# RG-LRU tail rescheduled across the input-projection steps, with its sums of squares pre-added on the Vector engine

A Trainium2 kernel in raw Bass, reviewed for correctness before it was run.

## The reference

~~~python
import jax, jax.numpy as jnp
from jax import lax
import numpy as np
D_MODEL = 1024
BATCH = 1
SEQ = 512
DEPTH = 1
ATTN_HEADS = 8
HEAD_DIM = 64
ATTN_WIDTH = ATTN_HEADS * HEAD_DIM
ROT_DIM = HEAD_DIM // 4
ROPE_THETA = 500000.0
DILATED_PATTERNS = ((128, 1), (512, 4), (2048, 16))
Q_BLOCK = 128
LRU_WIDTH = D_MODEL - ATTN_WIDTH
LRU_BLOCKS = 8
LRU_BLOCK = LRU_WIDTH // LRU_BLOCKS
CONV_WIDTH = 4
LRU_C = 8.0
IN_WIDTH = 3 * ATTN_WIDTH + 2 * LRU_WIDTH
D_FF = 4 * D_MODEL
EPS = 1e-6
kernel_name = "hymba_style_rglru_dilated_attn_block"
def rms_norm(x, g):
    xf = x.astype(jnp.float32)
    y = xf * lax.rsqrt(jnp.mean(xf * xf, axis=-1, keepdims=True) + EPS)
    return (y * g.astype(jnp.float32)).astype(x.dtype)
def partial_rope(x, cos, sin):
    half = ROT_DIM // 2
    xf = x.astype(jnp.float32)
    x1 = xf[..., :half]
    x2 = xf[..., half:ROT_DIM]
    c = cos[None, :, None, :]
    s = sin[None, :, None, :]
    out = jnp.concatenate([x1 * c - x2 * s, x2 * c + x1 * s, xf[..., ROT_DIM:]], axis=-1)
    return out.astype(x.dtype)
def dilated_attention(q, k, v):
    B, S, H, Dh = q.shape
    scale = HEAD_DIM ** -0.5
    n_blocks = S // Q_BLOCK
    def one_block(start):
        qb = lax.dynamic_slice_in_dim(q, start, Q_BLOCK, axis=1)
        t = start + jnp.arange(Q_BLOCK)
        outs, lses = [], []
        for w, d in DILATED_PATTERNS:
            offs = jnp.arange(w // d + 1) * d
            idx = t[:, None] - offs[None, :]
            valid = idx >= 0
            idx = jnp.maximum(idx, 0)
            kg = jnp.take(k, idx, axis=1)
            vg = jnp.take(v, idx, axis=1)
            s = jnp.einsum('bqhd,bqnhd->bhqn', qb, kg,
                           preferred_element_type=jnp.float32) * scale
            s = jnp.where(valid[None, None], s, -jnp.inf)
            lse = jax.nn.logsumexp(s, axis=-1)
            p = jnp.exp(s - lse[..., None])
            o = jnp.einsum('bhqn,bqnhd->bqhd', p, vg.astype(jnp.float32))
            outs.append(o)
            lses.append(lse)
        alpha = jax.nn.softmax(jnp.stack(lses, axis=0), axis=0)
        alpha = jnp.transpose(alpha, (0, 1, 3, 2))[..., None]
        out = jnp.sum(alpha * jnp.stack(outs, axis=0), axis=0)
        return out.astype(q.dtype)
    starts = jnp.arange(n_blocks) * Q_BLOCK
    blocks = lax.map(one_block, starts)
    return jnp.transpose(blocks, (1, 0, 2, 3, 4)).reshape(B, S, H, Dh)
def _lin_comb(left, right):
    a1, b1 = left
    a2, b2 = right
    return a1 * a2, a2 * b1 + b2
def rg_lru_branch(xb, gate_in, conv_w, conv_b, w_r, b_r, w_i, b_i, lam):
    B, S, _ = xb.shape
    xp = jnp.pad(xb, ((0, 0), (CONV_WIDTH - 1, 0), (0, 0)))
    xc = conv_b + sum(xp[:, j:j + S] * conv_w[j] for j in range(CONV_WIDTH))
    xf = xc.astype(jnp.float32)
    xblk = xf.reshape(B, S, LRU_BLOCKS, LRU_BLOCK)
    r = jax.nn.sigmoid(jnp.einsum('bsnc,ncd->bsnd', xblk, w_r.astype(jnp.float32))
                       + b_r.astype(jnp.float32)).reshape(B, S, LRU_WIDTH)
    i = jax.nn.sigmoid(jnp.einsum('bsnc,ncd->bsnd', xblk, w_i.astype(jnp.float32))
                       + b_i.astype(jnp.float32)).reshape(B, S, LRU_WIDTH)
    log_a = -LRU_C * r * jax.nn.softplus(-lam.astype(jnp.float32))
    a = jnp.exp(log_a)
    bx = jnp.sqrt(-jnp.expm1(2.0 * log_a)) * (i * xf)
    _, h = lax.associative_scan(_lin_comb, (a, bx), axis=1)
    y = jax.nn.gelu(gate_in.astype(jnp.float32)) * h
    return y.astype(xb.dtype)
def setup_inputs(seed: int = 0) -> dict:
    key = jax.random.key(seed)
    ks = jax.random.split(key, 20)
    f32 = jnp.float32
    nrm = lambda k, shape, scale: jax.random.normal(k, shape, f32) * scale
    gain = lambda k, shape: 1.0 + 0.02 * jax.random.normal(k, shape, f32)
    x = jax.random.normal(ks[0], (BATCH, SEQ, D_MODEL), f32)
    u = jax.random.uniform(ks[9], (DEPTH, LRU_WIDTH), f32, 0.9, 0.999)
    a0 = u ** (1.0 / LRU_C)
    lru_lambda = jnp.log(a0) - jnp.log1p(-a0)
    return {
        "x": x,
        "norm1_g": gain(ks[1], (DEPTH, D_MODEL)),
        "w_in": nrm(ks[2], (DEPTH, D_MODEL, IN_WIDTH), D_MODEL ** -0.5),
        "conv_w": nrm(ks[3], (DEPTH, CONV_WIDTH, LRU_WIDTH), CONV_WIDTH ** -0.5),
        "conv_b": nrm(ks[4], (DEPTH, LRU_WIDTH), 0.02),
        "w_rgate": nrm(ks[5], (DEPTH, LRU_BLOCKS, LRU_BLOCK, LRU_BLOCK), LRU_BLOCK ** -0.5),
        "b_rgate": nrm(ks[6], (DEPTH, LRU_BLOCKS, LRU_BLOCK), 0.02),
        "w_igate": nrm(ks[7], (DEPTH, LRU_BLOCKS, LRU_BLOCK, LRU_BLOCK), LRU_BLOCK ** -0.5),
        "b_igate": nrm(ks[8], (DEPTH, LRU_BLOCKS, LRU_BLOCK), 0.02),
        "lru_lambda": lru_lambda,
        "attn_out_g": gain(ks[10], (DEPTH, ATTN_WIDTH)),
        "lru_out_g": gain(ks[11], (DEPTH, LRU_WIDTH)),
        "w_out": nrm(ks[12], (DEPTH, D_MODEL, D_MODEL), D_MODEL ** -0.5),
        "norm2_g": gain(ks[13], (DEPTH, D_MODEL)),
        "w_mlp_up": nrm(ks[14], (DEPTH, D_MODEL, D_FF), D_MODEL ** -0.5),
        "w_mlp_down": nrm(ks[15], (DEPTH, D_FF, D_MODEL), D_FF ** -0.5),
        "final_g": gain(ks[16], (D_MODEL,)),
    }
def reference(x, norm1_g, w_in, conv_w, conv_b, w_rgate, b_rgate, w_igate, b_igate,
              lru_lambda, attn_out_g, lru_out_g, w_out, norm2_g, w_mlp_up, w_mlp_down,
              final_g):
    B, S, _ = x.shape
    pos = jnp.arange(S, dtype=jnp.float32)
    inv_freq = ROPE_THETA ** (-jnp.arange(0, ROT_DIM, 2, dtype=jnp.float32) / ROT_DIM)
    ang = pos[:, None] * inv_freq[None, :]
    cos, sin = jnp.cos(ang), jnp.sin(ang)
    splits = [ATTN_WIDTH, 2 * ATTN_WIDTH, 3 * ATTN_WIDTH, 3 * ATTN_WIDTH + LRU_WIDTH]
    h = x
    for l in range(DEPTH):
        u = rms_norm(h, norm1_g[l])
        z = u @ w_in[l]
        q, k, v, xl, gl = jnp.split(z, splits, axis=-1)
        q = partial_rope(q.reshape(B, S, ATTN_HEADS, HEAD_DIM), cos, sin)
        k = partial_rope(k.reshape(B, S, ATTN_HEADS, HEAD_DIM), cos, sin)
        v = v.reshape(B, S, ATTN_HEADS, HEAD_DIM)
        attn = dilated_attention(q, k, v).reshape(B, S, ATTN_WIDTH)
        lru = rg_lru_branch(xl, gl, conv_w[l], conv_b[l], w_rgate[l], b_rgate[l],
                            w_igate[l], b_igate[l], lru_lambda[l])
        mixed = jnp.concatenate([rms_norm(attn, attn_out_g[l]),
                                 rms_norm(lru, lru_out_g[l])], axis=-1)
        h = h + mixed @ w_out[l]
        u = rms_norm(h, norm2_g[l])
        f = jnp.square(jax.nn.relu(u @ w_mlp_up[l]))
        h = h + f @ w_mlp_down[l]
    return rms_norm(h, final_g)
_drawn_inputs = setup_inputs
def setup_inputs(seed=0):
    import zlib
    import numpy as np
    out = dict(_drawn_inputs(seed))
    spreads = {}
    factors = {'b_rgate': 8.0,
     'b_igate': 8.0,
     'attn_out_g': 5.121,
     'lru_out_g': 5.056,
     'norm2_g': 3.597,
     'final_g': 2.856}
    for name, (base, spread) in spreads.items():
        noise = np.random.default_rng([zlib.crc32(name.encode()), seed]).standard_normal(out[name].shape)
        drawn = base * np.exp(spread * noise) if base else spread * noise
        out[name] = __import__('jax').numpy.asarray(drawn.astype(out[name].dtype))
    for name, factor in factors.items():
        out[name] = (out[name] * factor).astype(out[name].dtype)
    return out
~~~

## The kernel before

This version passed the check below.

Parts that the change does not touch are left out, as marked.

~~~python
import concourse.bass as bass
from concourse import mybir
from contextlib import ExitStack
SEQ, D_MODEL, D_FF = 512, 1024, 4096
HEADS, HEAD_DIM, ROT = 8, 64, 16
WIDTH = HEADS * HEAD_DIM
CONV_WIDTH = 4
EPS = 1e-6
P = 128
COLS = 512
TILES = SEQ // P
KB = D_MODEL // P
CB = WIDTH // P
UNIT_KB = 2
PANEL_UNITS = KB // UNIT_KB
RAW = 4
RING = 6
MLP_RING = 8
GROUP_FF = 1024
GROUPS = D_FF // GROUP_FF
PARAM_ROWS = CONV_WIDTH * CB + 5 * CB
MASKED = -1e30
IN_PANELS = [("q", 0), ("xl", 3), ("gl", 4), ("k", 1), ("v", 2)]
IN_UNITS = PANEL_UNITS * len(IN_PANELS)
IN_STEPS = TILES * len(IN_PANELS)
OUT_UNITS = 2 * PANEL_UNITS
MIX_UNITS = IN_UNITS + OUT_UNITS
GROUP_UNITS = 4 * PANEL_UNITS
GROUP_STEPS = 8
ITEMS = HEADS * TILES
BANKS = 4
def layer_kernel(nc, x, norm1_g, w_in, conv_w, conv_b, w_rgate, b_rgate, w_igate, b_igate, lru_lambda,
# ... lines 33 to 35 left out
    ALU, ACT, AX = mybir.AluOpType, mybir.ActivationFunctionType, mybir.AxisListType
# ... lines 37 to 41 left out
    with ctx:
        def sb(name, shape, dt=f32, stack=ctx):
            return stack.enter_context(nc.sbuf_tensor(name, shape, dt))
        def sem(name):
            return ctx.enter_context(nc.semaphore(name))
# ... lines 47 to 54 left out
        ident = sb("ident", [P, P])
        ones = sb("ones", [P, 1])
        minus_half = sb("minus_half", [P, TILES])
        bias8 = sb("bias8", [P, SEQ])
# ... lines 59 to 68 left out
        rstd = sb("rstd", [P, 5, TILES])
        lru_sq = sb("lru_sq", [P, TILES])
        neg_max = sb("neg_max", [P, ITEMS])
        denom = sb("denom", [P, ITEMS])
# ... lines 73 to 78 left out
        gelu_g = sb("gelu_g", [P, CB, SEQ], stack=first)
        conv_in = sb("conv_in", [P, CB, SEQ + CONV_WIDTH - 1], stack=first)
        first.close()
        lru_hi = sb("lru_hi", [P, CB, SEQ], f32r, stack=mixer)
# ... lines 83 to 105 left out
        ps = [ctx.enter_context(nc.psum_tensor(f"ps{2 * n}{2 * n + 1}", [P, 2 * COLS], f32)) for n in range(4)]
        def bank(b, cols=COLS):
            return ps[b // 2][:, (b % 2) * COLS:(b % 2) * COLS + cols]
        x_in = [sem(f"x_in{t}") for t in range(TILES)]
        raw_in = [sem(f"raw_in{s}") for s in range(RAW)]
        gain1_in, gain2_in, final_gain_in = sem("gain1_in"), sem("gain2_in"), sem("final_gain_in")
        tables_in, param_in, gate_w_in = sem("tables_in"), sem("param_in"), sem("gate_w_in")
        out_stored = [sem(f"out_stored{b}") for b in range(2)]
        pool_step, consts_ready, gate_w_clear = sem("pool_step"), sem("consts_ready"), sem("gate_w_clear")
        hi_done, lo_done, unit_used = sem("hi_done"), sem("lo_done"), sem("unit_used")
        step_done, in_evac, out_evac = sem("step_done"), sem("in_evac"), sem("out_evac")
        sq_done, rstd_ready = sem("sq_done"), sem("rstd_ready")
        row_normed, rows_turned = sem("row_normed"), sem("rows_turned")
        u_hi_done, u_ready = sem("u_hi_done"), sem("u_ready")
        dve_step, params_turned, params_ready, decay_ready = sem("dve_step"), sem("params_turned"), sem("params_ready"), sem("decay_ready")
        exp_lam = sem("exp_lam")
        roped, qk_turned, qk_evac = sem("roped"), sem("qk_turned"), sem("qk_evac")
        conv_done, gates_done, sig_done = sem("conv_done"), sem("gates_done"), sem("sig_done")
        a_done, tanh_done, a_sq_done, ix_done = sem("a_done"), sem("tanh_done"), sem("a_sq_done"), sem("ix_done")
        root_arg, root_done, y_done = sem("root_arg"), sem("root_done"), sem("y_done")
        y_sq_done, lru_hi_done, lru_ready = sem("y_sq_done"), sem("lru_hi_done"), sem("lru_ready")
        lru_sum_done, lru_sum_read, lru_rstd = sem("lru_sum_done"), sem("lru_sum_read"), sem("lru_rstd")
        scores_done, max_done, exp_done = sem("scores_done"), sem("max_done"), sem("exp_done")
        prob_turned, even_evac, odd_evac, pv_done = sem("prob_turned"), sem("even_evac"), sem("odd_evac"), sem("pv_done")
        att_out, att_sq, att_gained, att_turned = sem("att_out"), sem("att_sq"), sem("att_gained"), sem("att_turned")
        att_hi_done, att_ready, att_rstd = sem("att_hi_done"), sem("att_ready"), sem("att_rstd")
        sq2_done, rstd2_ready, row2_normed, rows2_turned = sem("sq2_done"), sem("rstd2_ready"), sem("row2_normed"), sem("rows2_turned")
        u2_hi_done, u2_ready = sem("u2_hi_done"), sem("u2_ready")
        up_done, up_free, down_done, down_free = sem("up_done"), sem("up_free"), sem("down_done"), sem("down_free")
        relu_done, squared, f_hi_done, f_ready = sem("relu_done"), sem("squared"), sem("f_hi_done"), sem("f_ready")
        mlp_unit_used = sem("mlp_unit_used")
        sq3_done, rstd3_ready, final_normed = sem("sq3_done"), sem("rstd3_ready"), sem("final_normed")
        def slot_of(n):
            if n < MIX_UNITS:
                return n % RING
            m = (n - MIX_UNITS) % MLP_RING
            return RING + m if m < 2 else (MIX_UNITS + m - MLP_RING) % RING
        def wait_unit_released(eng, n):
            if n < IN_UNITS:
                panel, q = divmod(n, PANEL_UNITS)
                if q == PANEL_UNITS - 1:
# ... lines 147 to 235 left out
        def _(pool):
# ... lines 237 to 242 left out
            then(pool.affine_select(out=ident[:, :], in_=ident[:, :], compare_op=ALU.not_equal, fill=1.0, base=0,
                                    pattern=[[-1, P]], channel_multiplier=1))
            then(pool.memset(ones[:, :], 1.0))
            then(pool.memset(minus_half[:, :], -0.5))
            then(pool.memset(prob_t[:, :, :], 0.0))
            pool.memset(conv_in[:, :, 0:CONV_WIDTH - 1], 0.0).then_inc(consts_ready, 1)
            def inverse_rms(kind, t, n, total, done):
                width = D_MODEL if kind in (N1, N2, FIN) else WIDTH
                then(pool.tensor_scalar(mean_sq[:, kind, t:t + n], total, 1.0 / width, EPS, ALU.mult, ALU.add))
                pool.tensor_tensor(rstd[:, kind, t:t + n], mean_sq[:, kind, t:t + n], minus_half[:, 0:n], ALU.pow)\
                    .then_inc(done, 1)
            def add_halves(kind, t):
                then(pool.tensor_tensor(sum_sq[:, kind, t:t + 1], sum_sq[:, kind, t:t + 1],
                                        sum_sq[:, kind, TILES + t:TILES + t + 1], ALU.add))
            def rope_tile(r):
                t = r % TILES
# ... lines 259 to 268 left out
                pool.tensor_tensor(z[:, :, 0:half], rope_tmp[:, 0, :, 0:half], rope_tmp[:, 1, :, 0:half], ALU.subtract)
                then(pool.tensor_tensor(z[:, :, half:ROT], rope_tmp[:, 0, :, half:ROT], rope_tmp[:, 1, :, half:ROT], ALU.add))
                pool.tensor_copy(z[:, 0:1, 0:1], z[:, 0:1, 0:1]).then_inc(roped, 1)
            for t in range(TILES):
# ... lines 273 to 281 left out
            for r in range(2 * TILES):
                rope_tile(r)
            pool.wait_ge(lru_sum_read, 1)
            inverse_rms(LRU, 0, TILES, lru_sq[:, :], lru_rstd)
            for t in range(TILES):
                pool.wait_ge(att_sq, t + 1)
# ... lines 288 to 299 left out
        def _(pe):
# ... lines 301 to 312 left out
            def turn_rows(src, pair, t, done):
                for kb in range(KB):
                    last = pe.transpose(ps[pair][:, kb * P:(kb + 1) * P], src[:, t % 2, kb * P:(kb + 1) * P], ident[:, :])
                last.then_inc(done, 1)
            def turn_qk(r):
                pe.wait_ge(roped, r + 1)
                if r >= 2:
                    pe.wait_ge(qk_evac, r - 1)
                for c in range(CB):
                    last = pe.transpose(bank(6 + r % 2)[:, c * P:(c + 1) * P], prob[:, r % 3, c * P:(c + 1) * P], ident[:, :])
                last.then_inc(qk_turned, 1)
            def gates(c):
                pe.wait_ge(conv_done, c + 1)
                if c == 0:
                    pe.wait_ge(gate_w_in, 64)
                else:
                    pe.wait_ge(sig_done, 2 * c)
                pe.matmul(bank(2), gate_w[:, 0, c, :], hidden[:, c, :], start=True, stop=True)
                pe.matmul(bank(3), gate_w[:, 1, c, :], hidden[:, c, :], start=True, stop=True).then_inc(gates_done, 1)
            def lru_sums():
                pe.wait_ge(qk_evac, 2 * TILES)
                for c in range(CB):
                    pe.wait_ge(y_sq_done, c + 1)
                    for t in range(TILES):
                        last = pe.matmul(bank(7)[:, c * TILES + t:c * TILES + t + 1], conv_in[:, c, t * P:(t + 1) * P],
                                         ones[:, :], start=True, stop=True)
                last.then_inc(lru_sum_done, 1)
            def scores(i):
                t, h = divmod(i, HEADS)
                e, n = h % 2 * HEAD_DIM, (t + 1) * P
                if h == 0:
                    pe.wait_ge(qk_evac, TILES + t + 1)
                if i >= 2:
                    pe.wait_ge(max_done, i - 1)
                pe.matmul(bank(2 + i % 2, n), qT[e:e + HEAD_DIM, h // 2, t * P:(t + 1) * P],
                          kT[e:e + HEAD_DIM, h // 2, 0:n], start=True, stop=True).then_inc(scores_done, 1)
            def turn_probs(i):
                pe.wait_ge(exp_done, i + 1)
                for kt in range(i // HEADS + 1):
                    last = pe.transpose(bank(4 + i % 2)[:, kt * P:(kt + 1) * P], prob[:, i % 3, kt * P:(kt + 1) * P], ident[:, :])
                last.then_inc(prob_turned, 1)
            def weighted_values(i):
                t, h = divmod(i, HEADS)
                pe.wait_ge(odd_evac if i % 2 else even_evac, i // 2 + 1)
                if i == 0:
                    pe.wait_ge(in_evac, IN_STEPS - TILES + 1)
                if h == 0 and t:
                    pe.wait_ge(in_evac, IN_STEPS - TILES + t + 1)
                if h == 0 and t == 1:
                    pe.wait_ge(lru_sum_read, 1)
                if h == 0 and t >= 2:
                    pe.wait_ge(att_ready, t - 1)
                for kt in range(t + 1):
                    last = pe.matmul(bank(6 + t % 2)[:, h * HEAD_DIM:(h + 1) * HEAD_DIM],
                                     prob_t[:, i % 2, kt * P:(kt + 1) * P],
                                     values[:, kt, h * HEAD_DIM:(h + 1) * HEAD_DIM], start=(kt == 0), stop=(kt == t))
                last.then_inc(pv_done, 1)
            def turn_att(t):
                pe.wait_ge(att_gained, t + 1)
                for c in range(CB):
                    last = pe.transpose(bank(6 + t % 2)[:, c * P:(c + 1) * P], att[:, 1, c * P:(c + 1) * P], ident[:, :])
                last.then_inc(att_turned, 1)
            def attention_hook(k):
                if 1 <= k <= ITEMS:
                    scores(k - 1)
                if 3 <= k <= ITEMS + 2:
# ... lines 379 to 390 left out
            for panel, (what, _) in enumerate(IN_PANELS):
                for m in range(TILES):
# ... lines 393 to 397 left out
                    for kb in range(KB):
# ... lines 399 to 402 left out
                        if what in ("xl", "gl"):
                            last = channel_major(bank(s % 2), kb, m, n, k, kb == 0, kb == KB - 1)
                        else:
                            last = token_major(bank(s % 2), u_hi, u_lo, kb, m, n, k, kb == 0, kb == KB - 1)
                        if kb == KB - 1:
                            last.then_inc(step_done, 1)
# ... lines 409 to 411 left out
                            continue
                        if what == "q" and q == 1 and m < TILES - 1:
                            turn_rows1(m + 1)
                        if what == "q" and m == 1 and q == 3:
                            pe.wait_ge(param_in, 96)
                            pe.transpose(bank(7)[:, 0:PARAM_ROWS], param_rows[:, :],
                                         ident[0:PARAM_ROWS, 0:PARAM_ROWS]).then_inc(params_turned, 1)
                        if what == "xl" and q == 0:
                            turn_qk(m)
                        if what == "xl" and q == 0 and m >= 2:
                            gates(m - 2)
                        if what == "xl" and q == 3 and m == 3:
                            gates(2)
                        if what == "gl" and q == 3 and m == 0:
                            gates(3)
                        if what == "k" and q == 2 and m >= 1:
                            turn_qk(TILES + m - 1)
                        if what == "v":
                            if m == 0 and q == 1:
                                turn_qk(2 * TILES - 1)
                            if m == 0 and q == 3:
                                lru_sums()
                            attention_hook(4 * m + q)
            for hf in range(2):
                for t in range(TILES):
                    r = TILES * hf + t
                    if r < 2:
                        pe.wait_ge(in_evac, IN_STEPS - 1 + r)
                    else:
                        pe.wait_ge(out_evac, r - 1)
                    if r == 0:
                        pe.wait_ge(lru_ready, CB)
                    for kb in range(CB):
                        q, k = divmod(kb, UNIT_KB)
                        n = IN_UNITS + 2 * hf + q
                        if t == 0 and k == 0:
                            pe.wait_ge(lo_done, n + 1)
                        last = token_major(bank(r % 2), lru_hi, lru_lo, kb, t, n, k, kb == 0, kb == CB - 1)
                        if kb == CB - 1:
                            last.then_inc(step_done, 1)
                        elif t == TILES - 1 and k == UNIT_KB - 1:
# ... lines 453 to 455 left out
            for t in range(TILES):
                pe.wait_ge(att_ready, t + 1)
                for hf in range(2):
                    r = 8 + 2 * t + hf
                    pe.wait_ge(out_evac, r - 1)
                    for kb in range(CB):
                        q, k = divmod(kb, UNIT_KB)
                        n = IN_UNITS + 4 + 2 * hf + q
                        if t == 0 and k == 0:
                            pe.wait_ge(lo_done, n + 1)
                        last = token_major(bank(r % 2), att_hi, att_lo, kb, t, n, k, kb == 0, kb == CB - 1)
                        if kb == CB - 1:
                            last.then_inc(step_done, 1)
# ... lines 469 to 478 left out
            with pe.Fori(0, GROUPS) as i:
                for j in range(4):
                    for m in range(TILES):
                        step = TILES * (j % 2) + m
                        pe.wait_ge(up_free if j < 2 else down_free, 8 * i + step + 1)
                        dst = bank((0 if j < 2 else BANKS) + step % BANKS)
                        for kb in range(KB):
                            q, k = divmod(kb, UNIT_KB)
# ... lines 487 to 500 left out
        def _(act):
            act.dma_start(gain[:, :], norm1_g[0:1, :].to_broadcast([P, D_MODEL])).then_inc(gain1_in, 16)
            def split_hi(n):
                act.wait_ge(raw_in[n % RAW], 16 * (n // RAW + 1))
                wait_split_slot(act, n)
# ... lines 506 to 516 left out
            def evacuate(s):
# ... lines 518 to 525 left out
                elif what == "xl":
                    if m == 0:
                        act.wait_ge(consts_ready, 1)
                    dst = conv_in[:, m, CONV_WIDTH - 1:]
                elif what == "gl":
                    dst = gelu_g[:, m, :]
                else:
                    if m == 0:
                        act.wait_ge(root_arg, CB)
                    dst = values[:, m, :]
                act.activation(dst, bank(s % 2), ACT.Gelu_apprx_tanh if what == "gl" else ACT.Copy).then_inc(in_evac, 1)
            def sigmoids(c):
                act.wait_ge(gates_done, c + 1)
                if c == 0:
                    act.wait_ge(params_ready, 1)
                act.activation(gate_r[:, c, :], bank(2), ACT.Sigmoid, bias=params[:, 24 + c:25 + c]).then_inc(sig_done, 1)
                act.activation(gate_in[:, c, :], bank(3), ACT.Sigmoid, bias=params[:, 28 + c:29 + c]).then_inc(sig_done, 1)
            def decays(c):
                act.wait_ge(sig_done, 2 * c + 2)
                act.activation(decay_a[:, c, :], gate_r[:, c, :], ACT.Exp, scale=decay[:, 0, c:c + 1]).then_inc(a_done, 1)
                act.activation(gate_r[:, c, :], gate_r[:, c, :], ACT.Tanh, scale=decay[:, 1, c:c + 1]).then_inc(tanh_done, 1)
            def roots(c):
                act.wait_ge(root_arg, c + 1)
                act.activation(conv_in[:, c, 0:SEQ], conv_in[:, c, 0:SEQ], ACT.Sqrt).then_inc(root_done, 1)
            def lru_output(c):
                act.wait_ge(y_done, c + 1)
                act.activation(conv_in[:, c, 0:SEQ], hidden[:, c, :], ACT.Square).then_inc(y_sq_done, 1)
            def lru_output_hi(c):
                act.wait_ge(y_done, CB)
                act.activation(lru_hi[:, c, :], hidden[:, c, :], ACT.Copy, scale=params[:, 32 + c:33 + c]).then_inc(lru_hi_done, 1)
            def exponentials(i):
                n = (i // HEADS + 1) * P
# ... lines 558 to 560 left out
            def attention_hook(k):
# ... lines 562 to 564 left out
                if 0 <= i < ITEMS and i % 2 == 0:
                    n = (i // HEADS + 1) * P
                    act.wait_ge(prob_turned, i + 1)
                    if i >= 2:
                        act.wait_ge(pv_done, i - 1)
                    act.activation(prob_t[:, 0, 0:n], bank(4, n), ACT.Copy).then_inc(even_evac, 1)
                if k >= 12 and (k - 12) % HEADS == 0 and (k - 12) // HEADS < TILES:
                    t = (k - 12) // HEADS
# ... lines 573 to 576 left out
                if k >= 15 and (k - 15) % HEADS == 0 and (k - 15) // HEADS < TILES:
                    t = (k - 15) // HEADS
                    act.wait_ge(att_turned, t + 1)
                    act.activation(att_hi[:, :, t * P:(t + 1) * P], bank(6 + t % 2).rearrange("p (c s) -> p c s", s=P),
                                   ACT.Copy).then_inc(att_hi_done, 1)
            def row_sum2(t, hf):
                act.wait_ge(out_evac, 8 + 2 * t + hf + 1)
                if t:
                    act.wait_ge(sq2_done, 2 * t + hf - 1)
                act.activation(prob_t[:, hf, :], xs[:, t, hf * COLS:(hf + 1) * COLS], ACT.Square,
                               accum_out=sum_sq[:, N2, TILES * hf + t:TILES * hf + t + 1]).then_inc(sq2_done, 1)
            row_sum1(0)
            split_hi(0)
            u_hi_tile(0, rows_turned, u_hi_done)
            split_hi(1)
            row_sum1(1)
            split_hi(2)
            split_hi(3)
            u_hi_tile(1, rows_turned, u_hi_done)
            row_sum1(2)
            row_sum1(3)
            for s in range(IN_STEPS):
                panel, m = divmod(s, TILES)
                n = PANEL_UNITS * (panel + 1)
                if m == 0:
                    split_hi(n)
                if m == 1:
                    split_hi(n + 1)
                if m == 3:
                    split_hi(n + 2)
                    split_hi(n + 3)
                if s == 8:
                    sigmoids(3)
                if panel == 4:
                    for q in range(4):
                        attention_hook(4 * m + q)
                if s in (1, 2):
                    u_hi_tile(s + 1, rows_turned, u_hi_done)
                evacuate(s)
                if s == 2:
                    act.wait_ge(params_ready, 1)
                    act.activation(small[:, 0, :], params[:, 20:24], ACT.Abs).then_inc(exp_lam, 1)
                    act.wait_ge(exp_lam, 1)
                    act.activation(small[:, 1, :], small[:, 0, :], ACT.Exp, scale=-1.0).then_inc(exp_lam, 1)
                if 5 <= s <= 7:
                    sigmoids(s - 5)
                if s == 11:
                    act.wait_ge(decay_ready, 1)
                    for c in range(CB):
                        decays(c)
                if s == 12:
                    for c in range(CB):
                        roots(c)
                if s in (13, 14):
                    lru_output(2 * s - 26)
                    lru_output(2 * s - 25)
                if s == 15:
                    for c in range(CB):
                        lru_output_hi(c)
            for r in range(8):
                n = IN_UNITS + 4
                if r == 0:
                    split_hi(n)
                if r == 2:
                    split_hi(n + 1)
                if r == 5:
                    split_hi(n + 2)
                if r == 6:
                    split_hi(n + 3)
                attention_hook(16 + 2 * r)
                attention_hook(17 + 2 * r)
            for r in range(8):
                attention_hook(32 + 2 * r)
                attention_hook(33 + 2 * r)
                if r == 1:
                    act.wait_ge(pv_done, ITEMS)
                if r % 2 and r < 7:
                    row_sum2(r // 2, 0)
                    row_sum2(r // 2, 1)
                if 2 <= r < 6:
                    split_hi(MIX_UNITS + r - 2)
                if r in (4, 6):
                    u_hi_tile(r // 2 - 2, rows2_turned, u2_hi_done)
# ... lines 660 to 669 left out
            def activate(i, u):
                act.wait_ge(up_done, 8 * i + u + 1)
                if not (isinstance(i, int) and 8 * i + u - 1 <= 0):
                    act.wait_ge(squared, 8 * i + u - 1)
                act.activation(relu[:, u % 2, :], bank(u % BANKS), ACT.Relu).then_inc(up_free, 1)
                act.wait_ge(up_free, 8 * i + u + 1 + BANKS)
                act.activation(f_hi[:, u, :], relu[:, u % 2, :], ACT.Square).then_inc(f_hi_done, 1)
            def to_up1(i, first):
                for m in range(TILES):
                    if first:
                        split_hi(MIX_UNITS + PANEL_UNITS + m)
                    else:
                        split_hi_mlp(i, 1, m)
                    activate(i, m)
            def to_down(i):
# ... lines 685 to 687 left out
                for m in range(TILES):
                    split_hi_mlp(i, 3, m)
            to_up1(0, True)
            with act.Fori(0, GROUPS - 1) as i:
                to_down(i)
# ... lines 693 to 706 left out
        def _(dve):
# ... lines 708 to 727 left out
            def softplus():
                lam, e, z, z2, poly, rl = params[:, 20:24], small[:, 1, :], small[:, 2, :], small[:, 3, :], small[:, 4, :], small[:, 5, :]
                then(dve.tensor_scalar(z, e, 2.0, None, ALU.add))
                then(dve.reciprocal(z, z))
                then(dve.tensor_tensor(z, z, e, ALU.mult))
                then(dve.tensor_tensor(z2, z, z, ALU.mult))
                then(dve.tensor_scalar(poly, z2, 1.0 / 19, None, ALU.mult))
                for k in range(8, 0, -1):
                    then(dve.scalar_tensor_tensor(poly, poly, 1.0 / (2 * k + 1), z2, ALU.add, ALU.mult))
                then(dve.scalar_tensor_tensor(poly, poly, 1.0, z, ALU.add, ALU.mult))
                then(dve.tensor_scalar(rl, lam, -1.0, 0.0, ALU.mult, ALU.max))
                then(dve.scalar_tensor_tensor(poly, poly, 2.0, rl, ALU.mult, ALU.add))
                dve.tensor_scalar(decay[:, 0, :], poly, -8.0, None, ALU.mult)
                then(dve.tensor_scalar(decay[:, 1, :], poly, 8.0, None, ALU.mult))
                dve.tensor_scalar(small[:, 6, :], poly, 1.0, None, ALU.mult).then_inc(decay_ready, 1)
            def evacuate_qk(r):
                dve.wait_ge(qk_turned, r + 1)
                t = r % TILES
                dst = qT if r < TILES else kT
                dve.tensor_copy(dst[:, :, t * P:(t + 1) * P], bank(6 + r % 2).rearrange("p (c s) -> p c s", s=P)).then_inc(qk_evac, 1)
            def conv(c):
                dve.wait_ge(in_evac, TILES + c + 1)
                then(dve.tensor_scalar(hidden[:, c, :], conv_in[:, c, 0:SEQ], params[:, c:c + 1], params[:, 16 + c:17 + c],
                                       ALU.mult, ALU.add))
                for j in range(1, CONV_WIDTH):
                    ins = dve.scalar_tensor_tensor(hidden[:, c, :], conv_in[:, c, j:j + SEQ], params[:, j * CB + c:j * CB + c + 1],
                                                   hidden[:, c, :], ALU.mult, ALU.add)
                    if j < CONV_WIDTH - 1:
                        then(ins)
                ins.then_inc(conv_done, 1)
            def root_argument(c):
                dve.wait_ge(a_done, c + 1)
                dve.tensor_tensor(conv_in[:, c, 0:SEQ], decay_a[:, c, :], decay_a[:, c, :], ALU.mult).then_inc(a_sq_done, 1)
                dve.wait_ge(a_sq_done, c + 1)
                dve.wait_ge(tanh_done, c + 1)
                dve.scalar_tensor_tensor(conv_in[:, c, 0:SEQ], conv_in[:, c, 0:SEQ], 1.0, gate_r[:, c, :], ALU.add, ALU.mult)\
                   .then_inc(root_arg, 1)
            def gated_input(c):
                dve.wait_ge(sig_done, 2 * c + 2)
                dve.tensor_tensor(gate_in[:, c, :], gate_in[:, c, :], hidden[:, c, :], ALU.mult).then_inc(ix_done, 1)
            def recurrence(c):
                dve.wait_ge(root_done, c + 1)
                dve.wait_ge(ix_done, c + 1)
                then(dve.tensor_tensor(gate_in[:, c, :], gate_in[:, c, :], conv_in[:, c, 0:SEQ], ALU.mult))
                then(dve.tensor_tensor_scan(hidden[:, c, :], decay_a[:, c, :], gate_in[:, c, :], 0.0, ALU.mult, ALU.add))
                dve.tensor_tensor(hidden[:, c, :], hidden[:, c, :], gelu_g[:, c, :], ALU.mult).then_inc(y_done, 1)
            def lru_output_lo(c):
                dve.wait_ge(lru_hi_done, c + 1)
                dve.scalar_tensor_tensor(lru_lo[:, c, :], hidden[:, c, :], params[:, 32 + c:33 + c],
                                         lru_hi[:, c, :].bitcast(f32), ALU.mult, ALU.subtract).then_inc(lru_ready, 1)
            def attention_hook(k):
                if k >= 12 and (k - 12) % HEADS == 0 and (k - 12) // HEADS < TILES:
                    t = (k - 12) // HEADS
                    dve.wait_ge(pv_done, HEADS * (t + 1))
                    if t:
                        dve.wait_ge(att_gained, t)
                    then(dve.reciprocal(inv_denom[:, HEADS * t:HEADS * (t + 1)], denom[:, HEADS * t:HEADS * (t + 1)]))
                    dve.tensor_tensor(att[:, 0, :].rearrange("p (h d) -> p h d", d=HEAD_DIM),
                                      bank(6 + t % 2).rearrange("p (h d) -> p h d", d=HEAD_DIM),
                                      inv_denom[:, HEADS * t:HEADS * (t + 1)].unsqueeze(2).to_broadcast([P, HEADS, HEAD_DIM]),
                                      ALU.mult).then_inc(att_out, 1)
                if 1 <= k <= ITEMS:
                    i = k - 1
                    t = i // HEADS
                    n = (t + 1) * P
                    dve.wait_ge(scores_done, i + 1)
                    if i == 0:
                        dve.wait_ge(tables_in, 48)
                    if i >= 3:
                        dve.wait_ge(prob_turned, i - 2)
                    dve.tensor_tensor_reduce(out=prob[:, i % 3, 0:n], in0=bank(2 + i % 2, n), in1=bias8[:, SEQ - n:SEQ],
                                             scale=-1.0 / HEAD_DIM ** 0.5, scalar=3e38, op0=ALU.add, op1=ALU.min,
                                             accum_out=neg_max[:, i:i + 1]).then_inc(max_done, 1)
                i = k - 3
                if 0 <= i < ITEMS and i % 2:
                    n = (i // HEADS + 1) * P
                    dve.wait_ge(prob_turned, i + 1)
                    if i >= 2:
                        dve.wait_ge(pv_done, i - 1)
                    dve.tensor_copy(prob_t[:, 1, 0:n], bank(5, n)).then_inc(odd_evac, 1)
                if k >= 15 and (k - 15) % HEADS == 0 and (k - 15) // HEADS < TILES:
                    t = (k - 15) // HEADS
                    dve.wait_ge(att_hi_done, t + 1)
                    dve.tensor_tensor(att_lo[:, :, t * P:(t + 1) * P], bank(6 + t % 2).rearrange("p (c s) -> p c s", s=P),
                                      att_hi[:, :, t * P:(t + 1) * P].bitcast(f32), ALU.subtract).then_inc(att_ready, 1)
            def add_output(r):
# ... lines 814 to 821 left out
                    dve.wait_ge(att_rstd, t + 1)
                dve.wait_ge(step_done, IN_STEPS + r + 1)
                part = xs[:, t, hf * COLS:(hf + 1) * COLS]
                dve.scalar_tensor_tensor(part, bank(r % 2), scale, part, ALU.mult, ALU.add).then_inc(out_evac, 1)
            dve.wait_ge(gain1_in, 16)
            norm_rows(N1, 0, normed1, rstd_ready, row_normed)
            split_lo(0)
            u_lo_tile(0, u_hi_done, u_ready)
            split_lo(1)
            norm_rows(N1, 1, normed1, rstd_ready, row_normed)
            split_lo(2)
            split_lo(3)
            u_lo_tile(1, u_hi_done, u_ready)
            norm_rows(N1, 2, normed1, rstd_ready, row_normed, rows_turned)
            norm_rows(N1, 3, normed1, rstd_ready, row_normed, rows_turned)
            for s in range(IN_STEPS):
                panel, m = divmod(s, TILES)
                n = PANEL_UNITS * (panel + 1)
                if s == 7:
                    evacuate_qk(3)
                    conv(2)
                if s in (1, 2):
                    u_lo_tile(s + 1, u_hi_done, u_ready)
                if m == 0:
                    split_lo(n)
                if m == 1:
                    split_lo(n + 1)
                if m == 3:
                    split_lo(n + 2)
                    split_lo(n + 3)
                if s == 1:
                    dve.wait_ge(params_turned, 1)
                    dve.tensor_copy(params[:, :], bank(7)[:, 0:PARAM_ROWS]).then_inc(params_ready, 1)
                if s == 3:
                    dve.wait_ge(exp_lam, 2)
                    softplus()
                if 4 <= s <= 6:
                    evacuate_qk(m)
                if s in (5, 6, 8):
                    conv(s - 5)
                if panel == 2:
                    gated_input(m)
                if panel == 3 and m >= 1:
                    evacuate_qk(TILES + m - 1)
                if s == 12:
                    for c in range(CB):
                        root_argument(c)
                if s in (13, 14):
                    recurrence(2 * s - 26)
                    recurrence(2 * s - 25)
                if panel == 4:
                    if m == 0:
                        evacuate_qk(2 * TILES - 1)
                    for q in range(4):
                        attention_hook(4 * m + q)
                    if m == 0:
                        dve.wait_ge(lru_sum_done, 1)
                        dve.tensor_reduce(lru_sq[:, :], bank(7)[:, 0:CB * TILES].rearrange("p (c t) -> p t c", t=TILES),
                                          AX.X, ALU.add).then_inc(lru_sum_read, 1)
                    if m == 1:
                        for c in range(CB):
                            lru_output_lo(c)
            for r in range(8):
                n = IN_UNITS + 4
                if r == 0:
                    split_lo(n)
                if r == 2:
                    split_lo(n + 1)
                if r == 5:
                    split_lo(n + 2)
                if r == 6:
                    split_lo(n + 3)
                attention_hook(16 + 2 * r)
                attention_hook(17 + 2 * r)
                add_output(r)
            for r in range(8):
                attention_hook(32 + 2 * r)
                attention_hook(33 + 2 * r)
                add_output(8 + r)
                if r in (2, 4, 6):
# ... lines 902 to 924 left out
            def add_down(i, d):
                hf, t = divmod(d, TILES)
                dve.wait_ge(down_done, 8 * i + d + 1)
                part = xs[:, t, hf * COLS:(hf + 1) * COLS]
                dve.tensor_tensor(part, bank(BANKS + d % BANKS), part, ALU.add).then_inc(down_free, 1)
            def to_up1(i, first):
                for m in range(TILES):
# ... lines 932 to 936 left out
            def to_down(i):
# ... lines 938 to 940 left out
                for m in range(TILES):
                    split_lo_mlp(i, 3, m)
                    add_down(i, m)
            to_up1(0, True)
            with dve.Fori(0, GROUPS - 1) as i:
                to_down(i)
# ... lines 947 to 959 left out
_INS = ["x", "norm1_g", "w_in", "conv_w", "conv_b", "w_rgate", "b_rgate", "w_igate", "b_igate", "lru_lambda",
        "attn_out_g", "lru_out_g", "w_out", "norm2_g", "w_mlp_up", "w_mlp_down", "final_g"]
def kernel(**inputs):
# ... lines 963 to 975 left out
    args = [nc.dram_tensor(n, a.shape, mybir.dt.from_np(a.dtype), kind="ExternalInput").ap() for n, a in arrays.items()]
    args.append(nc.dram_tensor("out_0_dram", (1, SEQ, D_MODEL), mybir.dt.float32, kind="ExternalOutput").ap())
# ... lines 978 to 980 left out
~~~

## The change

The change spreads the recurrent branch more evenly over the k and v projection steps. The square roots move to step 13, the recurrences and squarings to steps 14 and 15, and the scaled high half to step 16, with two weight splits moved behind nearby ScalarE work. The four channel blocks of squares are first added together on VectorE under a new semaphore `y_sq_added`. TensorE then needs four one-column matmuls instead of sixteen, and the reduction over blocks becomes a plain copy out of PSUM.

~~~diff
--- before.py
+++ after.py
@@ -122,9 +122,9 @@
         roped, qk_turned, qk_evac = sem("roped"), sem("qk_turned"), sem("qk_evac")
         conv_done, gates_done, sig_done = sem("conv_done"), sem("gates_done"), sem("sig_done")
         a_done, tanh_done, a_sq_done, ix_done = sem("a_done"), sem("tanh_done"), sem("a_sq_done"), sem("ix_done")
         root_arg, root_done, y_done = sem("root_arg"), sem("root_done"), sem("y_done")
-        y_sq_done, lru_hi_done, lru_ready = sem("y_sq_done"), sem("lru_hi_done"), sem("lru_ready")
+        y_sq_done, y_sq_added, lru_hi_done, lru_ready = sem("y_sq_done"), sem("y_sq_added"), sem("lru_hi_done"), sem("lru_ready")
         lru_sum_done, lru_sum_read, lru_rstd = sem("lru_sum_done"), sem("lru_sum_read"), sem("lru_rstd")
         scores_done, max_done, exp_done = sem("scores_done"), sem("max_done"), sem("exp_done")
         prob_turned, even_evac, odd_evac, pv_done = sem("prob_turned"), sem("even_evac"), sem("odd_evac"), sem("pv_done")
         att_out, att_sq, att_gained, att_turned = sem("att_out"), sem("att_sq"), sem("att_gained"), sem("att_turned")
@@ -329,14 +329,11 @@
                     pe.wait_ge(sig_done, 2 * c)
                 pe.matmul(bank(2), gate_w[:, 0, c, :], hidden[:, c, :], start=True, stop=True)
                 pe.matmul(bank(3), gate_w[:, 1, c, :], hidden[:, c, :], start=True, stop=True).then_inc(gates_done, 1)
             def lru_sums():
-                pe.wait_ge(qk_evac, 2 * TILES)
-                for c in range(CB):
-                    pe.wait_ge(y_sq_done, c + 1)
-                    for t in range(TILES):
-                        last = pe.matmul(bank(7)[:, c * TILES + t:c * TILES + t + 1], conv_in[:, c, t * P:(t + 1) * P],
-                                         ones[:, :], start=True, stop=True)
+                pe.wait_ge(y_sq_added, CB - 1)
+                for t in range(TILES):
+                    last = pe.matmul(bank(7)[:, t:t + 1], conv_in[:, 0, t * P:(t + 1) * P], ones[:, :], start=True, stop=True)
                 last.then_inc(lru_sum_done, 1)
             def scores(i):
                 t, h = divmod(i, HEADS)
                 e, n = h % 2 * HEAD_DIM, (t + 1) * P
@@ -354,8 +351,9 @@
             def weighted_values(i):
                 t, h = divmod(i, HEADS)
                 pe.wait_ge(odd_evac if i % 2 else even_evac, i // 2 + 1)
                 if i == 0:
+                    pe.wait_ge(qk_evac, 2 * TILES)
                     pe.wait_ge(in_evac, IN_STEPS - TILES + 1)
                 if h == 0 and t:
                     pe.wait_ge(in_evac, IN_STEPS - TILES + t + 1)
                 if h == 0 and t == 1:
@@ -428,9 +426,9 @@
                             turn_qk(TILES + m - 1)
                         if what == "v":
                             if m == 0 and q == 1:
                                 turn_qk(2 * TILES - 1)
-                            if m == 0 and q == 3:
+                            if m == 1 and q == 3:
                                 lru_sums()
                             attention_hook(4 * m + q)
             for hf in range(2):
                 for t in range(TILES):
@@ -597,15 +595,16 @@
             row_sum1(3)
             for s in range(IN_STEPS):
                 panel, m = divmod(s, TILES)
                 n = PANEL_UNITS * (panel + 1)
-                if m == 0:
+                if m == 0 and s != 12:
                     split_hi(n)
                 if m == 1:
                     split_hi(n + 1)
                 if m == 3:
                     split_hi(n + 2)
-                    split_hi(n + 3)
+                    if s != 15:
+                        split_hi(n + 3)
                 if s == 8:
                     sigmoids(3)
                 if panel == 4:
                     for q in range(4):
@@ -624,14 +623,18 @@
                     act.wait_ge(decay_ready, 1)
                     for c in range(CB):
                         decays(c)
                 if s == 12:
+                    split_hi(n)
+                if s == 13:
                     for c in range(CB):
                         roots(c)
-                if s in (13, 14):
-                    lru_output(2 * s - 26)
-                    lru_output(2 * s - 25)
+                if s in (14, 15):
+                    lru_output(2 * s - 28)
+                    lru_output(2 * s - 27)
                 if s == 15:
+                    split_hi(n + 3)
+                if s == 16:
                     for c in range(CB):
                         lru_output_hi(c)
             for r in range(8):
                 n = IN_UNITS + 4
@@ -770,8 +773,14 @@
                 dve.wait_ge(ix_done, c + 1)
                 then(dve.tensor_tensor(gate_in[:, c, :], gate_in[:, c, :], conv_in[:, c, 0:SEQ], ALU.mult))
                 then(dve.tensor_tensor_scan(hidden[:, c, :], decay_a[:, c, :], gate_in[:, c, :], 0.0, ALU.mult, ALU.add))
                 dve.tensor_tensor(hidden[:, c, :], hidden[:, c, :], gelu_g[:, c, :], ALU.mult).then_inc(y_done, 1)
+            def add_squares(c):
+                dve.wait_ge(y_sq_done, c + 1)
+                if c > 1:
+                    dve.wait_ge(y_sq_added, c - 1)
+                dve.tensor_tensor(conv_in[:, 0, 0:SEQ], conv_in[:, 0, 0:SEQ], conv_in[:, c, 0:SEQ], ALU.add)\
+                   .then_inc(y_sq_added, 1)
             def lru_output_lo(c):
                 dve.wait_ge(lru_hi_done, c + 1)
                 dve.scalar_tensor_tensor(lru_lo[:, c, :], hidden[:, c, :], params[:, 32 + c:33 + c],
                                          lru_hi[:, c, :].bitcast(f32), ALU.mult, ALU.subtract).then_inc(lru_ready, 1)
@@ -838,9 +847,10 @@
                 panel, m = divmod(s, TILES)
                 n = PANEL_UNITS * (panel + 1)
                 if s == 7:
                     evacuate_qk(3)
-                    conv(2)
+                if s in (7, 8):
+                    conv(s - 5)
                 if s in (1, 2):
                     u_lo_tile(s + 1, u_hi_done, u_ready)
                 if m == 0:
                     split_lo(n)
@@ -856,30 +866,30 @@
                     dve.wait_ge(exp_lam, 2)
                     softplus()
                 if 4 <= s <= 6:
                     evacuate_qk(m)
-                if s in (5, 6, 8):
+                if s in (5, 6):
                     conv(s - 5)
                 if panel == 2:
                     gated_input(m)
                 if panel == 3 and m >= 1:
                     evacuate_qk(TILES + m - 1)
                 if s == 12:
                     for c in range(CB):
                         root_argument(c)
-                if s in (13, 14):
-                    recurrence(2 * s - 26)
-                    recurrence(2 * s - 25)
+                if s in (14, 15):
+                    recurrence(2 * s - 28)
+                    recurrence(2 * s - 27)
                 if panel == 4:
                     if m == 0:
                         evacuate_qk(2 * TILES - 1)
+                        for c in range(1, CB):
+                            add_squares(c)
                     for q in range(4):
                         attention_hook(4 * m + q)
-                    if m == 0:
+                    if m == 1:
                         dve.wait_ge(lru_sum_done, 1)
-                        dve.tensor_reduce(lru_sq[:, :], bank(7)[:, 0:CB * TILES].rearrange("p (c t) -> p t c", t=TILES),
-                                          AX.X, ALU.add).then_inc(lru_sum_read, 1)
-                    if m == 1:
+                        dve.tensor_copy(lru_sq[:, :], bank(7)[:, 0:TILES]).then_inc(lru_sum_read, 1)
                         for c in range(CB):
                             lru_output_lo(c)
             for r in range(8):
                 n = IN_UNITS + 4
~~~

## The check

The check is the build for the chip, then a run in the instruction-level simulator with its race detector on. The run must end, and the outputs must be finite and agree with the reference within bounds. The ways it can end:

A. it passes
B. a data race: two accesses to the same memory (SBUF, PSUM or DRAM) that nothing orders, a PSUM bank conflict among them
C. a semaphore race: a wait that different increments can meet, or an increment or clear that is not ordered with a wait and can change what the wait sees
D. deadlock or hang: instructions wait on each other for ever, whether the build finds the cycle, the simulator stops, or the run times out
E. NaN or inf turns up in an output or on the way
F. wrong values: finite, but they differ from the reference by more than the check allows
G. a read of memory that was never written or still holds another tile's data, or an access out of bounds
H. the build refuses the kernel: no space, an operand or instruction that the hardware rules do not allow, or a check of the builder such as low-precision accumulation
I. the chip stops the program with an error

## The review, before the run

The main risk is order. Three in-order queues (ScalarE, VectorE, TensorE) have had work moved relative to each other, so each moved item is traced against the others. Steps 12 to 15 are the k panel, where `n` is 16. Steps 16 to 19 are the v panel.

**Step 12.** ScalarE now runs `split_hi(16)` after `evacuate(12)`. VectorE calls `split_lo(16)` at the top of step 12. TensorE's step 12 needs only units 12–15, which are split in steps 8–11, so `evacuate(12)` needs nothing from VectorE's step 12. This is safe.

**Steps 13 and 14.**
- `roots` at step 13 waits on `root_arg`, which VectorE supplies in step 12.
- `recurrence(0)` and `recurrence(1)` in VectorE's step 14 wait on `root_done` from ScalarE's step 13.
- `lru_output(0)` and `lru_output(1)` wait on `y_done` up to 2, which those recurrences give.
- `turn_qk(4)` and `turn_qk(5)` run in TensorE steps 13 and 14, so `evacuate_qk(4)` and `evacuate_qk(5)` are served.

**Step 15, the least trusted place.** ScalarE's order is now:
- `split_hi(18)`
- `evacuate(15)`
- `lru_output(2)`, which does `act.wait_ge(y_done, c + 1)` for 3
- `lru_output(3)`, for 4
- `split_hi(n + 3)`, which is unit 19

VectorE's order in step 15 was not changed around the splits. Under `if m == 3:` it runs `split_lo(n + 2)` and `split_lo(n + 3)`, then `evacuate_qk(6)`, and only then `recurrence(2)` and `recurrence(3)`.

After step 14 `y_done` stands at 2. The third and fourth increments come only from `recurrence(2)` and `recurrence(3)`, and these sit behind `split_lo(19)` in VectorE's queue.

The body of `split_lo` is not shown. It forms the residue of the raw weight against its rounded high half, and TensorE takes `lo_done` alone as proof that both halves exist. It must therefore wait for `hi_done` to reach 20.

That increment comes from `split_hi(19)`, which sits behind `lru_output(2)` in ScalarE's queue. ScalarE waits for `y_done` 3 while VectorE waits for `hi_done` 20. Each holds the instruction the other needs, and no other engine increments either semaphore.

In the old order `split_hi(19)` ran before `evacuate(15)` and all recurrences were issued by step 14, so this cycle did not exist. TensorE would then stop in step 16 for lack of unit 19.

**Other suspicions, for the case that `split_lo` does not wait:**
- `add_squares`: c=1 waits for `y_sq_done` 2, which covers blocks 0 and 1. c=2 and c=3 wait for `y_sq_added` 1 and 2. `lru_sums` waits for `CB - 1` = 3. Three increments meet these waits.
- Bank 7: `lru_sums` lost its `qk_evac` wait. `weighted_values(0)` now waits for `qk_evac` 8 and should come before hook 7 in TensorE's order. `evacuate_qk(7)` also precedes `add_squares` on VectorE.
- `weighted_values` for t=1 still waits for `lru_sum_read` 1, so bank 7 is read before it is reused.
- VectorE at step 17 waits for `lru_sum_done` after hooks 4–7. TensorE issues `lru_sums` before its hook 7, so this adds no cycle.
- `lru_output_hi` at step 16 waits for `y_done` 4. `lru_output_lo` runs in VectorE's step 17 and waits for `lru_hi_done`.
- `conv(3)` now precedes `split_lo(12)` in step 8. It waits for `in_evac` 8, from `evacuate(7)`, which does not need unit 12.
- Numerics: the sum over blocks is only reassociated in fp32. `lru_sq[:, t]` still holds the sum for token tile t, with the same shape.

Chances: A 4%, B 2%, C 1%, D 91%, E 0.5%, F 0.5%, G 0.5%, H 0.5%, I 0%.

Forecast: D

## The result

The version deadlocked.

~~~text
DeadlockException: Deadlock detected!
simulate(): machine quiescent with 56 timeline(s) still parked — deadlock:
  core 0 I-1012: parked on DeviceAcquire { device: Engine { engine: PE, component: WAIT_STAGE }, role: OTHER, parts: DeviceParts { mask: 65535, mode: 0 } }
  core 0 I-1012: parked on SemWait { wait: SyncWait { sync_type: semaphore, id: 120, ant_name: Some("lo_done"), wait_mode: sem_ge_imm, wait_value: Some(20), wait_reg: None }, receive_overhead_ns: 29 }
  core 0 I-1013: parked on DeviceAcquire { device: Engine { engine: PE, component: WAIT_STAGE }, role: OTHER, parts: DeviceParts { mask: 65535, mode: 0 } }
  core 0 I-1014: parked on DeviceAcquire { device: Engine { engine: PE, component: WAIT_STAGE }, role: OTHER, parts: DeviceParts { mask: 65535, mode: 0 } }
  core 0 I-1015: parked on DeviceAcquire { device: Engine { engine: PE, component: WAIT_STAGE }, role: OTHER, parts: DeviceParts { mask: 65535, mode: 0 } }
  core 0 I-1016: parked on DeviceAcquire { device: Engine { engine: PE, component: WAIT_STAGE }, role: OTHER, parts: DeviceParts { mask: 65535, mode: 0 } }
  core 0 I-1017: parked on DeviceAcquire { device: Engine { engine: PE, component: WAIT_STAGE }, role: OTHER, parts: DeviceParts { mask: 65535, mode: 0 } }
  core 0 I-1019: parked on DeviceAcquire { device: Engine { engine: PE, component: WAIT_STAGE }, role: OTHER, parts: DeviceParts { mask: 65535, mode: 0 } }
  core 0 I-1021: parked on DeviceAcquire { device: Engine { engine: PE, component: WAIT_STAGE }, role: OTHER, parts: DeviceParts { mask: 65535, mode: 0 } }
  core 0 I-1032: parked on DeviceAcquire { device: Engine { engine: PE, component: ISSUE_QUEUE }, role: OTHER, parts: DeviceParts { mask: 65535, mode: 0 } }
  core 0 I-107: parked on SemWait
~~~

## The repair

A later version passed the same check. Against the failing version:

~~~diff
--- before.py
+++ after.py
@@ -622,23 +622,23 @@
                 if s == 11:
                     act.wait_ge(decay_ready, 1)
                     for c in range(CB):
                         decays(c)
                 if s == 12:
                     split_hi(n)
                 if s == 13:
                     for c in range(CB):
                         roots(c)
+                if s == 15:
+                    split_hi(n + 3)
                 if s in (14, 15):
                     lru_output(2 * s - 28)
                     lru_output(2 * s - 27)
-                if s == 15:
-                    split_hi(n + 3)
                 if s == 16:
                     for c in range(CB):
                         lru_output_hi(c)
             for r in range(8):
                 n = IN_UNITS + 4
                 if r == 0:
                     split_hi(n)
                 if r == 2:
                     split_hi(n + 1)
~~~

## Which parts matter

Each of these was run through the same check:

- only the part of the repair at lines 631 to 631 (from `if s in (14, 15):`) of the failing version: failed with a data race ("RaceCondition: Single-core race (core 0) / READ(raw) without proper synchronization with prior op WRITE(raw) that updates raw_in3 to 96, but this READ only waited on raw_in3 >= 80. The prior op is SDMA packets on HWDGE queue of SP (qSPDynamicHW) engines 0,1,2,3,4,5,6,7,8,9,10,11,12,13,14,15 (#34 on engine 0). / Prior Instruction I-107 :  SP DMACopy wait:S[lo_done]>=20 out=[dt.float32@raw_set+3072:[[4096, 128], [512, 2], [1, 512]]] in=[dt.float32@in_w_out_dram_set+786944:[[1024, 128], [131072, 2], [1, 512]]] queue=qSPDynamicHW mode=Copy oob_is_err=True cc")
- only the part of the repair at lines 634 to 635 (from `if s == 15:`) of the failing version: deadlocked, as before

## Why

The fault is in step 15 of the input projection, where ScalarE and VectorE now perform related work in opposite orders. In that step `panel` is 3, `m` is 3 and `n` is 16, so `n + 3` is unit 19.

ScalarE's code order in step 15 is:
- `split_hi(n + 2)`, while `split_hi(n + 3)` is skipped by `if s != 15:`
- `evacuate(s)`
- `lru_output(2 * s - 28)` and `lru_output(2 * s - 27)`, for blocks 2 and 3
- only then `split_hi(n + 3)`, under `if s == 15:`

VectorE's code order in step 15 is:
- `split_lo(n + 2)` and `split_lo(n + 3)`
- `evacuate_qk(TILES + m - 1)`
- `recurrence(2 * s - 28)` and `recurrence(2 * s - 27)`, for blocks 2 and 3

After step 14, `y_done` stands at 2. `lru_output(2)` runs `act.wait_ge(y_done, c + 1)` for 3. The increment it needs is in `recurrence(2)`, which stands behind `split_lo(19)` in VectorE's queue.

`split_lo(19)` needs the high half of unit 19, which `split_hi(19)` makes. That call stands behind `lru_output(2)` in ScalarE's queue. So each engine waits for an instruction queued behind the other engine's wait.

The tool message fits this. TensorE's I-1012 is parked on `lo_done` with `wait_value: Some(20)`, the count reached when the low half of unit 19 is done. TensorE is a victim, not part of the cycle. The printed list is cut off before any ScalarE or VectorE wait appears.

The repair moves `split_hi(n + 3)` ahead of the two `lru_output` calls, still after `evacuate(s)`. ScalarE then makes the high half of unit 19 before it asks for `y_done` 3. VectorE can pass `split_lo(19)`, run the recurrences and raise `y_done`. This removes the circular wait itself, so it is a cure and does not merely silence the check.

The runs of parts show that it must be a move.
- With only the insertion, unit 19's high half is split twice. The cycle is gone: I-107, which waits for `S[lo_done]>=20`, now issues and writes raw slot 3. The second call still waits only for `raw_in3 >= 80`, which is 16 × (19 // 4 + 1). I-107 takes that semaphore to 96, so the second read races with the refill of the slot. This race belongs to the half-repair, not to the original fault.
- With only the deletion, unit 19's high half is not made in step 15 at all. `lru_output(2)` still waits for `recurrence(2)` behind `split_lo(19)`, and the run deadlocked as before.

The rest of the change survives untouched in the passing version. That covers `add_squares` and `y_sq_added`, the four-matmul `lru_sums`, the `qk_evac` wait now in `weighted_values`, the copy into `lru_sq`, the reordered `conv(3)`, the moved `roots` and the step-12 move of `split_hi(n)`.

The evidence leaves two things open. The body of `split_lo` is left out, so its wait on `hi_done` is inferred from the cycle and the two runs. Running the recurrences ahead of `split_lo(n + 3)` on VectorE might also break the cycle (not run).

## On a chip

The same hang is to be expected on a chip: the Trainium skill ("TensorE: Matmul & The Clock Gate") describes the ScalarE and VectorE queues as strict FIFO, so neither engine could pass its blocked wait. The page "Debugging Trainium Hangs" lists an unsatisfiable set of semaphore waits as a kernel-level cause of hangs, which end in an execution timeout. No chip run is shown.

## The review in hindsight

The review was right, in both the letter and the place. The deciding step was to write out step 15 for both engines and notice that "VectorE's order in step 15 was not changed around the splits". It then set the `y_done` count of 2 against the wait for 3 and found `split_hi(19)` behind that wait. It also foretold that TensorE "would then stop in step 16 for lack of unit 19", which agrees with the parked wait on `lo_done` 20.

One link was inferred: that `split_lo` waits for `hi_done` to reach 20. The review said that the body was not shown and gave a reason for the inference. Its sentence that no other engine increments either semaphore agrees with the printed code for `y_done`, where `recurrence` holds the one printed increment, but for `hi_done` it rests on lines left out. The part runs support the conclusion all the same.

## What to carry to other kernels

When an instruction is moved later in one engine's queue, list the waits it now stands behind. For each of those waits, find the increment in the other engine's queue and check that nothing ahead of that increment needs the moved instruction. Do this separately for every step in which the moved pieces meet: here the similar move in step 12 was harmless and the one in step 15 closed a cycle. Repair such a fault by moving the call, because adding a second call without deleting the first turned this deadlock into a data race on a refilled buffer.
